# A change to a kernel

A Trainium2 kernel in Tile for eight cores. Each change is traced through the code before it is run; then its result is given, and at the end why.

## The inputs

From the reference program:

~~~python
D_MODEL = 2048
BATCH = 1
SEQ = 512
DEPTH = 1
HEAD_DIM = 128
D_MIX = D_MODEL
GLA_HEADS = D_MIX // 2 // HEAD_DIM
GLA_DK = HEAD_DIM // 2
GLA_DV = HEAD_DIM
GLA_RANK = 16
GLA_TAU = 16.0
GLA_CHUNK = 64
FOX_HEADS = D_MIX // 4 // HEAD_DIM
FOX_BLOCK = 128
MEM_HEADS = 4
MEM_TOKENS = 256
N_OUT_HEADS = GLA_HEADS + FOX_HEADS + MEM_HEADS
D_FF = 4 * D_MODEL
EPS = 1e-6
kernel_name = "hymba_gla_fox_memory_layer"
_drawn_inputs = setup_float32
def setup_float32(seed: int = 0) -> dict:
    key = jax.random.key(0)
    ks = jax.random.split(key, 20)
    n = jax.random.normal
    d_in = sum(_in_widths())
    return {
        "x": n(ks[0], (BATCH, SEQ, D_MODEL), jnp.float32),
        "mem": n(ks[1], (BATCH, MEM_TOKENS, D_MODEL), jnp.float32),
        "attn_norm_g": 1.0 + 0.02 * n(ks[2], (D_MODEL,), jnp.float32),
        "w_in": n(ks[3], (D_MODEL, d_in), jnp.float32) * D_MODEL ** -0.5,
        "gla_a_w2": n(ks[4], (GLA_RANK, GLA_HEADS * GLA_DK), jnp.float32) * GLA_RANK ** -0.5,
        "gla_a_b": 0.5 * n(ks[5], (GLA_HEADS * GLA_DK,), jnp.float32),
        "fox_f_b": 3.0 + 0.5 * n(ks[6], (FOX_HEADS,), jnp.float32),
        "fox_q_norm_g": 1.0 + 0.02 * n(ks[7], (HEAD_DIM,), jnp.float32),
        "fox_k_norm_g": 1.0 + 0.02 * n(ks[8], (HEAD_DIM,), jnp.float32),
        "mem_norm_g": 1.0 + 0.02 * n(ks[9], (D_MODEL,), jnp.float32),
        "w_mem_kv": n(ks[10], (D_MODEL, 2 * MEM_HEADS * HEAD_DIM), jnp.float32) * D_MODEL ** -0.5,
        "mem_q_norm_g": 1.0 + 0.02 * n(ks[11], (HEAD_DIM,), jnp.float32),
        "mem_k_norm_g": 1.0 + 0.02 * n(ks[12], (HEAD_DIM,), jnp.float32),
        "out_norm_g": 1.0 + 0.02 * n(ks[13], (N_OUT_HEADS * HEAD_DIM,), jnp.float32),
        "w_out": n(ks[14], (N_OUT_HEADS * HEAD_DIM, D_MODEL), jnp.float32) * (N_OUT_HEADS * HEAD_DIM) ** -0.5,
        "mlp_norm_g": 1.0 + 0.02 * n(ks[15], (D_MODEL,), jnp.float32),
        "w_up": n(ks[16], (D_MODEL, D_FF), jnp.float32) * D_MODEL ** -0.5,
        "w_down": n(ks[17], (D_FF, D_MODEL), jnp.float32) * D_FF ** -0.5,
    }
def setup_float32(seed=0):
    import zlib
    import numpy as np
    out = dict(_drawn_inputs(seed))
    spreads = {}
    factors = {'attn_norm_g': 2.889,
     'fox_q_norm_g': 8.0,
     'fox_k_norm_g': 8.0,
     'mem_norm_g': 7.567,
     'mem_q_norm_g': 8.0,
     'mem_k_norm_g': 8.0,
     'out_norm_g': 5.206,
     'mlp_norm_g': 9.009}
    for name, (base, spread) in spreads.items():
        noise = np.random.default_rng([zlib.crc32(name.encode()), seed]).standard_normal(out[name].shape)
        drawn = base * np.exp(spread * noise) if base else spread * noise
        out[name] = __import__('jax').numpy.asarray(drawn.astype(out[name].dtype))
    for name, factor in factors.items():
        out[name] = (out[name] * factor).astype(out[name].dtype)
    return out
def setup_inputs():
    return {k: jnp.asarray(v).astype(jnp.bfloat16) for k, v in setup_float32(0).items()}
~~~

## The kernel

This version passes the check below.

~~~python
import numpy as np
import concourse.bass as bass
from concourse import mybir
BF = mybir.dt.bfloat16
F32 = mybir.dt.float32
U8 = mybir.dt.uint8
AF = mybir.ActivationFunctionType
ALU = mybir.AluOpType
AX = mybir.AxisListType
GROUP = [list(range(8))]
EPS = 1e-6
NEG = -1.0e30
def input_shard_spec():
    eight = ("core_a", "core_b", "hbm")
    return {"w_up": (None, eight), "w_down": (None, eight)}
def _tables():
    flags = np.zeros((8, 2), np.float32)
    thr = np.zeros((8, 512), np.float32)
    for c in range(8):
        fox = c < 4
        flags[c] = [float(fox), float(not fox)]
        thr[c] = np.arange(512) if fox else 255.0
    return flags, thr
def kernel(tc, ins, outs):
    import ml_dtypes
    nc = tc.nc
    bf16 = ml_dtypes.bfloat16
    out = outs[0]
    x = ins["x"][0]
    mem = ins["mem"][0]
    w_in = ins["w_in"].rearrange("(k p) c -> p k c", p=128)
    w_mkv = ins["w_mem_kv"].rearrange("(k p) c -> p k c", p=128)
    w_out = ins["w_out"].rearrange("(k p) c -> p k c", p=128)
    w_up = ins["w_up"].rearrange("(k p) c -> p k c", p=128)
    w_dn = ins["w_down"].rearrange("(r f p) c -> p f r c", p=128, r=8)
    flags_np, thr_np = _tables()
    per_core = np.zeros((8, 128, 6), np.float32)
    per_core[:, :, 0:2] = flags_np[:, None, :]
    per_core[:, :, 2:6] = thr_np.reshape(8, 4, 128).transpose(0, 2, 1)
    per_core_d = nc.inline_tensor(per_core, name="hy_core")
    ident_d = nc.inline_tensor(np.eye(128, dtype=np.float32).astype(bf16), name="hy_ident")
    tri_np = (np.arange(128)[:, None] <= np.arange(128)[None, :]).astype(np.float32)
    band_np = tri_np.astype(bf16)
    band_d = nc.inline_tensor(band_np, name="hy_band")
    jj, ii = np.meshgrid(np.arange(128), np.arange(128), indexing="ij")
    keep_np = ((jj // 32 == ii // 32) & (jj <= ii)).astype(np.uint8)
    keep_d = nc.inline_tensor(keep_np, name="hy_keep")
    pid = nc.sync.partition_id()
    pid_pool = nc.gpsimd.partition_id()
    is_mem = pid // 4
    import contextlib
    with contextlib.ExitStack() as st:
        cst = st.enter_context(tc.sbuf_pool(name="cst", bufs=1))
        big = st.enter_context(tc.sbuf_pool(name="big", bufs=1))
        wk = st.enter_context(tc.sbuf_pool(name="wk", bufs=1))
        ps = st.enter_context(tc.psum_pool(name="ps", bufs=6))
        pst = st.enter_context(tc.psum_pool(name="pst", bufs=2))
        def psum(shape, dt=F32, name="mm"):
            return ps.tile(shape, dt, name=name, tag="mm")
        def psum_t(shape, dt=BF, name="tr"):
            return pst.tile(shape, dt, name=name, tag="tr")
        nc.scalar.preload_act_table_set("natural_log_exp_and_others")
        st.enter_context(tc.manual_schedule(engines={mybir.EngineType.PE, mybir.EngineType.SP}))
        wz = wk.tile([128, 512], BF, name="wz", tag="sq")
        nc.vector.memset(wz[:], 0.0)
        pw = psum([128, 512], name="pw")
        def warm(n, pw):
            for _ in range(n):
                nc.tensor.matmul(pw[:], lhsT=wz[:, 0:128], rhs=wz[:], start=True, stop=True)
        warm(4, pw)
        pid_pe = nc.tensor.partition_id()
        koff = (pid_pe // 4) * 512
        warm(4, pw)
        def col(dst, start, n):
            nc.sync.dma_start(out=dst, in_=w_in[:, :, bass.ds(start, n)])
        def unit(name, shape, dt=BF, tag=None):
            return big.tile(shape, dt, name=name, tag=tag or name)
        grow = cst.tile([32, 128], BF, name="grow")
        ident = cst.tile([128, 128], BF, name="ident")
        w2 = cst.tile([16, 128], BF, name="w2")
        ab = cst.tile([128, 1], BF, name="ab")
        for hh in range(2):
            nc.gpsimd.dma_start(out=w2[:, hh * 64:hh * 64 + 64], in_=ins["gla_a_w2"][:, bass.ds(pid_pool * 64, 64)])
            nc.gpsimd.dma_start(out=ab[hh * 64:hh * 64 + 64, :], in_=ins["gla_a_b"][bass.ds(pid_pool * 64, 64)].unsqueeze(1))
        pcore = cst.tile([128, 6], F32, name="pcore")
        nc.gpsimd.dma_start(out=pcore[:], in_=per_core_d[bass.ds(pid_pool, 1), :, :].rearrange("o p c -> (o p) c"))
        fb4 = cst.tile([128, 1], BF, name="fb4")
        nc.gpsimd.dma_start(out=fb4[:], in_=ins["fox_f_b"][bass.ds(pid_pool % 4, 1)].unsqueeze(1).to_broadcast([128, 1]))
        band = cst.tile([128, 128], BF, name="band")
        keep = cst.tile([128, 128], U8, name="keep")
        xr01, xr23, mr01 = [unit(n, [128, 2, 2048]) for n in ("xr01", "xr23", "mr01")]
        xr = [xr01[:, 0], xr01[:, 1], xr23[:, 0], xr23[:, 1]]
        mr = [mr01[:, 0], mr01[:, 1]]
        wp = [unit(f"wp{i}", [128, 2, 16, 128]) for i in range(3)]
        wqk, wq_, wk_, wv_, wgg, wgf = [wp[i // 2][:, i % 2] for i in range(6)]
        wv3 = unit("wv3", [128, 16, 146])
        nc.sync.dma_start(out=xr[0], in_=x[0:128, :])
        nc.sync.dma_start(out=ident[:], in_=ident_d[:, :])
        nc.sync.dma_start(out=grow[0:16, :], in_=ins["attn_norm_g"].rearrange("(k p) -> k p", p=128))
        nc.sync.dma_start(out=grow[16:32, :], in_=ins["mem_norm_g"].rearrange("(k p) -> k p", p=128))
        for b in range(1, 3):
            nc.sync.dma_start(out=xr[b], in_=x[b * 128:(b + 1) * 128, :])
        for kk in range(2):
            nc.sync.dma_start(out=xr[3][:, kk * 1024:(kk + 1) * 1024], in_=x[384:512, kk * 1024:(kk + 1) * 1024])
        for k in (0, 4, 8, 12):
            for i in range(2):
                nc.sync.dma_start(out=wqk[:, k:k + 4, i * 64:i * 64 + 64], in_=w_in[:, k:k + 4, bass.ds(pid * 64 + i * 512, 64)])
        for k in (0, 8):
            nc.sync.dma_start(out=wq_[:, k:k + 8, :], in_=w_in[:, k:k + 8, bass.ds(3088 + pid * 128 + is_mem * 1540, 128)])
        col(wv3[:, :, 128:144], 3072, 16)
        col(wv3[:, :, 144:145], 5136 + (pid % 4), 1)
        for k in (0, 8):
            nc.sync.dma_start(out=wv3[:, k:k + 8, 0:128], in_=w_in[:, k:k + 8, bass.ds(1024 + pid * 128, 128)])
        flags, thr = pcore[:, 0:2], pcore[:, 2:6]
        for b in range(2):
            nc.sync.dma_start(out=mr[b], in_=mem[b * 128:(b + 1) * 128, :])
        hg4 = cst.tile([128, 4], BF, name="hg4")
        for i, n in enumerate(["fox_q_norm_g", "mem_q_norm_g", "fox_k_norm_g", "mem_k_norm_g"]):
            nc.sync.dma_start(out=hg4[:, i:i + 1], in_=ins[n][:].unsqueeze(1))
        with tc.If(pid < 4) as cmp:
            for k in (0, 8):
                nc.sync.dma_start(out=wk_[:, k:k + 8, :], in_=w_in[:, k:k + 8, bass.ds(3600 + pid * 128, 128)])
            col(wv_, 4112 + pid * 128, 128)
        with cmp.Else():
            for k in (0, 8):
                nc.sync.dma_start(out=wk_[:, k:k + 8, :], in_=w_mkv[:, k:k + 8, bass.ds((pid % 4) * 128, 128)])
            nc.sync.dma_start(out=wv_, in_=w_mkv[:, :, bass.ds(512 + (pid % 4) * 128, 128)])
        nc.sync.dma_start(out=band[:], in_=band_d[:, :])
        nc.sync.dma_start(out=keep[:], in_=keep_d[:, :])
        gout = cst.tile([128, 256], BF, name="gout")
        og_g = ins["out_norm_g"]
        nc.sync.dma_start(out=gout[:, 0:128], in_=og_g[bass.ds(pid * 128, 128)].unsqueeze(0).to_broadcast([128, 128]))
        nc.sync.dma_start(out=gout[:, 128:256], in_=og_g[bass.ds(1024 + pid * 128, 128)].unsqueeze(0).to_broadcast([128, 128]))
        col(wgg, 2048 + pid * 128, 128)
        col(wgf, 4624 + pid * 128 + is_mem * 516, 128)
        wo = unit("wo", [128, 16, 256])
        for kb in range(0, 16, 8):
            nc.sync.dma_start(out=wo[:, kb:kb + 8, :], in_=w_out[:, kb:kb + 8, bass.ds(pid * 256, 256)])
        xow = cst.tile([128, 4, 256], BF, name="xow")
        nc.sync.dma_start(out=xow[:], in_=x.rearrange("(b p) d -> p b d", p=128)[:, :, bass.ds(pid * 256, 256)])
        gmc = cst.tile([128, 2], BF, name="gmc")
        for i in range(2):
            nc.sync.dma_start(out=gmc[:, i:i + 1], in_=ins["mlp_norm_g"][bass.ds(pid * 256 + i * 128, 128)].unsqueeze(1))
        wu = unit("wu", [128, 16, 1024])
        for k in [2 * r + i for i in range(2) for r in range(8)][:13]:
            nc.sync.dma_start(out=wu[:, k, :], in_=w_up[:, k, :])
        identf = cst.tile([128, 128], F32, name="identf")
        eps = cst.tile([128, 1], F32, name="eps")
        nc.vector.memset(eps[:], EPS)
        onesb = cst.tile([128, 128], BF, name="onesb")
        nc.vector.memset(onesb[:], 1.0)
        xT = big.tile([128, 16, 1024], BF, name="xT")
        A = cst.tile([128, 4, 128], BF, name="A")
        iot = cst.tile([128, 512], F32, name="iot")
        nc.gpsimd.iota(iot[:], pattern=[[1, 512]], base=0, channel_multiplier=0,
                       allow_small_or_imprecise_dtypes=True)
        rst = cst.tile([128, 8, 64], F32, name="rst")
        nc.gpsimd.memset(rst[:], 1.0)
        nc.gpsimd.memset(rst[:, :, 0:1], 0.0)
        u45 = unit("u45", [128, 2048], F32, "wd3")
        Crow = u45[:, 1536:2048]
        bias = [u45[:, 0:256], u45[:, 256:512], u45[:, 512:896], u45[:, 896:1408]]
        NB = [256, 256, 384, 512]
        for b in range(4):
            nc.gpsimd.tensor_scalar(out=bias[b], in0=iot[:, 0:NB[b]], scalar1=thr[:, b:b + 1], scalar2=NEG, op0=ALU.is_gt, op1=ALU.mult)
        gT = cst.tile([128, 32], F32, name="gT")
        pg = psum_t([128, 32], BF, "pg")
        nc.tensor.transpose(pg[:], grow[:], ident[0:32, 0:32])
        nc.vector.tensor_copy(gT[:], pg[:])
        nc.vector.tensor_copy(identf[:], ident[:])
        ss = cst.tile([128, 8], F32, name="ss")
        junk = wk.tile([128, 2048], BF, name="junk", tag="PT")
        def transposed(src, kk, bank):
            pt = bank([128, 8, 128], BF)
            for k8 in range(8):
                k = kk * 8 + k8
                nc.tensor.transpose(pt[:, k8, :], src[:, k * 128:(k + 1) * 128], ident[:])
            return pt
        def gained(pt, c0, g0, kk, eng, lo=0, hi=8):
            if eng == "v":
                nc.vector.tensor_tensor(
                    out=xT[:, kk * 8 + lo:kk * 8 + hi, c0:c0 + 128], in0=pt[:, lo:hi],
                    in1=gT[:, g0 + kk * 8 + lo:g0 + kk * 8 + hi].unsqueeze(2).to_broadcast([128, hi - lo, 128]), op=ALU.mult)
            else:
                for k8 in range(lo, hi):
                    k = kk * 8 + k8
                    nc.scalar.activation(out=xT[:, k, c0:c0 + 128], in_=pt[:, k8, :], func=AF.Copy,
                                         scale=gT[:, g0 + k:g0 + k + 1])
        def transpose_half(src, c0, g0, kk, eng, bank=psum_t):
            gained(transposed(src, kk, bank), c0, g0, kk, eng)
        def rsqrt_mean(dst, src, d):
            nc.scalar.activation(out=dst, in_=src, func=AF.Ln, scale=1.0 / d, bias=eps[0:src.shape[0], :])
            nc.scalar.activation(out=dst, in_=dst, func=AF.Exp, scale=-0.5)
        def proj(p, w, moving, k0=0, k1=16):
            for k in range(k0, k1):
                nc.tensor.matmul(p[:], lhsT=w[:, k, :], rhs=moving(k), start=(k == 0), stop=(k == 15))
        xmov = lambda k: xT[:, k, 0:512]
        smov = lambda k: xT[:, k, bass.ds(koff, 512)]
        def m_block(b, kk, eng):
            transpose_half(mr[b], 512 + b * 128, 16, kk, eng, psum)
        def square(src, col, eng):
            if eng == "s":
                nc.scalar.activation(out=junk[:], in_=src, func=AF.Square, accum_out=ss[:, col:col + 1])
            else:
                nc.vector.scalar_tensor_tensor(out=junkv[:], in0=src, scalar=1.0, in1=src, op0=ALU.mult, op1=ALU.mult,
                                               accum_out=ss[:, col:col + 1])
        gab = cst.tile([128, 4, 16], BF, name="gab")
        ffc_t = cst.tile([128, 4], F32, name="ffc")
        ffc = ffc_t[:]
        vg = cst.tile([128, 4, 128], BF, name="vg")
        rx = cst.tile([128, 4], F32, name="rx")
        def gv_mm(p, b, k0, k1):
            for k in range(k0, k1):
                nc.tensor.matmul(p[:], lhsT=xT[:, k, b * 128:(b + 1) * 128], rhs=wv3[:, k, 0:145],
                                 start=(k == 0), stop=(k == 15))
        def gv_block(b, p=None):
            if p is None:
                p = psum([128, 145])
                gv_mm(p, b, 0, 8)
            gv_mm(p, b, 8, 16)
            nc.vector.tensor_scalar(out=gab[:, b, :], in0=p[:, 128:144], scalar1=rx[:, b:b + 1], scalar2=None, op0=ALU.mult)
            nc.vector.tensor_scalar(out=ffc_t[:, b:b + 1], in0=p[:, 144:145], scalar1=rx[:, b:b + 1], scalar2=None, op0=ALU.mult)
            nc.scalar.activation(out=vg[:, b, :], in_=p[:, 0:128], func=AF.Copy, scale=rx[:, b:b + 1])
        gq = cst.tile([128, 2], F32, name="gq")
        g2 = cst.tile([128, 2], F32, name="g2")
        for i in range(2):
            nc.gpsimd.tensor_scalar(out=gq[:, i:i + 1], in0=hg4[:, 2 * i:2 * i + 1], scalar1=flags[:, 0:1], scalar2=None, op0=ALU.mult)
            nc.gpsimd.tensor_scalar(out=g2[:, i:i + 1], in0=hg4[:, 2 * i + 1:2 * i + 2], scalar1=flags[:, 1:2], scalar2=None, op0=ALU.mult)
        nc.gpsimd.tensor_tensor(out=gq[:], in0=gq[:], in1=g2[:], op=ALU.add)
        nc.gpsimd.tensor_scalar(out=gq[:, 0:1], in0=gq[:, 0:1], scalar1=128.0 ** -0.5, scalar2=None, op0=ALU.mult)
        abf = cst.tile([128, 1], F32, name="abf")
        nc.gpsimd.tensor_copy(abf[:], ab[:])
        fbf = cst.tile([128, 1], F32, name="fbf")
        nc.gpsimd.tensor_copy(fbf[:], fb4[:])
        qsc = cst.tile([128, 1], F32, name="qsc")
        nc.gpsimd.memset(qsc[0:64, :], 0.125)
        nc.gpsimd.memset(qsc[64:128, :], 1.0)
        sgn = cst.tile([128, 1], F32, name="sgn")
        nc.gpsimd.memset(sgn[0:64, :], 1.0 / 16.0)
        nc.gpsimd.memset(sgn[64:128, :], -1.0 / 16.0)
        Bl = cst.tile([128, 8], F32, name="Bl")
        nc.gpsimd.memset(Bl[0:64, :], 0.0)
        nc.gpsimd.memset(ss[:, 6:8], 0.0)
        kt = cst.tile([64, 2, 8, 2, 32], BF, name="kt")
        nc.gpsimd.memset(kt[:, 1, :, 1, :], 0.0)
        kh = cst.tile([128, 4, 2, 64], BF, name="kh")
        nc.gpsimd.memset(kh[:], 0.0)
        ae = cst.tile([128, 2, 4], F32, name="ae")
        aeb = cst.tile([128, 2, 4, 128], BF, name="aeb")
        u23 = unit("u23", [128, 4, 512], F32, "xr23")
        u01 = unit("u01", [128, 4, 512], F32, "xr01")
        def norm_floor(i, src):
            nc.gpsimd.tensor_scalar(out=ae[:, i, :], in0=src, scalar1=EPS / 16.0, scalar2=128.0 * EPS * EPS, op0=ALU.mult, op1=ALU.add)
            nc.gpsimd.tensor_copy(aeb[:, i], ae[:, i, :].unsqueeze(2).to_broadcast([128, 4, 128]))
        def raw_square(p, tag):
            sq = wk.tile([128, 512], BF, name="sq", tag=tag)
            nc.scalar.activation(out=sq[:], in_=p[:], func=AF.Square)
            return sq
        def raw_norm_sum(sq, i):
            p2 = psum([128, 512])
            nc.tensor.matmul(p2[:], lhsT=onesb[:], rhs=sq[:], start=True, stop=False)
            for b in range(4):
                nc.tensor.matmul(p2[:, b * 128:(b + 1) * 128], lhsT=aeb[:, i, b, :], rhs=ident[:], start=False, stop=(b == 3))
            return p2
        def scaled(p, g, rr, name):
            qn = cst.tile([128, 512], BF, name=name)
            nc.vector.scalar_tensor_tensor(out=qn[:], in0=p[:], scalar=g, in1=rr[:], op0=ALU.mult, op1=ALU.mult)
            return qn
        with tc.manual_schedule(engines={mybir.EngineType.DVE, mybir.EngineType.Activation}):
            transpose_half(xr[0], 0, 0, 0, "v", psum)
            pair = [psum([128, 4, 256], BF, "pair") for _ in range(2)]
            for b in range(2):
                for k8 in range(8):
                    nc.tensor.transpose(pair[k8 // 4][:, k8 % 4, b * 128:b * 128 + 128], xr[b][:, 1024 + k8 * 128:1152 + k8 * 128], ident[:])
                if b == 0:
                    transpose_half(xr[1], 128, 0, 0, "v", psum)
            for k8 in range(8):
                nc.scalar.activation(out=xT[:, 8 + k8, 0:256], in_=pair[k8 // 4][:, k8 % 4, :], func=AF.Copy,
                                     scale=gT[:, 8 + k8:9 + k8])
            transpose_half(xr[2], 256, 0, 0, "v", psum)
            late2 = transposed(xr[2], 1, psum)
            last0 = transposed(xr[3], 0, psum)
            gained(last0, 384, 0, 0, "v", 0, 4)
            gained(late2, 256, 0, 1, "v", 0, 4)
            gained(last0, 384, 0, 0, "s", 4, 8)
            gained(late2, 256, 0, 1, "s", 4, 8)
            transpose_half(xr[3], 384, 0, 1, "v", psum)
            nc.gpsimd.memset(xT[:, :, 768:1024], 0.0)
            nc.gpsimd.memset(A[:], 0.0)
            junkv = unit("junkv", [128, 2048], BF, "oA0")
            for b in range(4):
                square(xr[b], b, "ssvv"[b])
            rsqrt_mean(rx[:], ss[:, 0:4], 2048)
            norm_floor(0, ss[:, 0:4])
            pqk = psum([128, 512])
            warm(1, pqk)
            proj(pqk, wqk, xmov)
            pq = psum_t([128, 512], F32, "pq")
            proj(pq, wq_, xmov, 0, 8)
            proj(pq, wq_, xmov, 8, 16)
            sqq = raw_square(pq, "sq")
            rb = wk.tile([128, 4, 128], F32, name="rb")
            nc.vector.tensor_copy(rb[:], rx[:].unsqueeze(2).to_broadcast([128, 4, 128]))
            pr = psum([128, 512])
            for b in range(4):
                nc.tensor.transpose(pr[:, b * 128:(b + 1) * 128], rb[:, b, :], identf[:])
            Rx = cst.tile([128, 512], F32, name="Rx")
            nc.scalar.copy(Rx[:], pr[:])
            QK = u23[:, 0]
            nc.vector.scalar_tensor_tensor(out=QK, in0=pqk[:], scalar=qsc[:], in1=Rx[:], op0=ALU.mult, op1=ALU.mult)
            pg2 = [psum([128, 145]) for _ in range(2)]
            for b in range(2):
                gv_mm(pg2[b], b, 0, 8)
            gv_block(0, pg2[0])
            square(mr[0], 4, "s")
            gv_block(1, pg2[1])
            square(mr[1], 5, "s")
            m_block(0, 0, "v")
            m_block(0, 1, "v")
            gv_block(2)
            m_block(1, 0, "v")
            m_block(1, 1, "s")
            gv_block(3)
            pk = psum([128, 512])
            proj(pk, wk_, smov, 0, 2)
            pga = psum_t([16, 512], BF, "pga")
            for b in range(4):
                nc.tensor.transpose(pga[:, b * 128:(b + 1) * 128], gab[:, b, :], ident[:])
            gaT = cst.tile([16, 512], BF, name="gaT")
            nc.vector.tensor_copy(gaT[:], pga[:])
            t4 = wk.tile([128, 4], F32, name="lst4")
            lf = cst.tile([128, 4], F32, name="lf")
            nc.scalar.activation(out=t4[:], in_=ffc, func=AF.Abs, bias=fbf[:])
            nc.scalar.activation(out=t4[:], in_=t4[:], func=AF.Exp, scale=-1.0)
            nc.scalar.activation(out=t4[:], in_=t4[:], func=AF.Ln, bias=1.0)
            nc.vector.tensor_scalar(out=lf[:], in0=ffc, scalar1=fbf[:], scalar2=0.0, op0=ALU.add, op1=ALU.min)
            p2q = raw_norm_sum(sqq, 0)
            rrq = wk.tile([128, 512], F32, name="rr", tag="rr")
            nc.scalar.activation(out=rrq[:], in_=p2q[:], func=AF.Ln, scale=1.0 / 128)
            nc.scalar.activation(out=rrq[:], in_=rrq[:], func=AF.Exp, scale=-0.5)
            lfh = cst.tile([128, 4], BF, name="lfh")
            lfl = cst.tile([128, 4], BF, name="lfl")
            nc.vector.tensor_tensor(out=lf[:], in0=lf[:], in1=t4[:], op=ALU.subtract)
            nc.vector.tensor_scalar(out=lf[:], in0=lf[:], scalar1=flags[:, 0:1], scalar2=None, op0=ALU.mult)
            nc.vector.tensor_copy(lfh[:], lf[:])
            nc.vector.tensor_tensor(out=lfl[:], in0=lf[:], in1=lfh[:], op=ALU.subtract)
            lfb = wk.tile([128, 2, 4, 128], BF, name="lfb")
            nc.gpsimd.tensor_copy(lfb[:, 0], lfh[:].unsqueeze(2).to_broadcast([128, 4, 128]))
            nc.gpsimd.tensor_copy(lfb[:, 1], lfl[:].unsqueeze(2).to_broadcast([128, 4, 128]))
            proj(pk, wk_, smov, 2, 6)
            pz = psum([128, 512])
            nc.tensor.matmul(pz[:], lhsT=w2[:], rhs=gaT[:], start=True, stop=True)
            proj(pk, wk_, smov, 6, 12)
            la = u23[:, 1]
            t = wk.tile([128, 512], F32, name="lst")
            nc.scalar.activation(out=t[:], in_=pz[:], func=AF.Abs, bias=abf[:])
            nc.scalar.activation(out=t[:], in_=t[:], func=AF.Exp, scale=-1.0)
            nc.scalar.activation(out=t[:], in_=t[:], func=AF.Ln, bias=1.0)
            qn = scaled(pq, gq[:, 0:1], rrq, "qn")
            nc.vector.tensor_scalar(out=la, in0=pz[:], scalar1=abf[:], scalar2=0.0, op0=ALU.add, op1=ALU.min)
            nc.vector.tensor_tensor(out=la, in0=la, in1=t[:], op=ALU.subtract)
            pc = psum([128, 512])
            for b in range(4):
                for hl in range(2):
                    nc.tensor.matmul(pc[:, b * 128:b * 128 + 128], lhsT=lfb[:, hl, b, :], rhs=band[:],
                                     start=(b == 0 and hl == 0), stop=(b == 3 and hl == 1))
            proj(pk, wk_, smov, 12, 16)
            nc.scalar.copy(Crow[:, 0:128], pc[:, 0:128])
            skk = raw_square(pk, "vT")
            for b in range(1, 4):
                nc.scalar.activation(out=Crow[:, b * 128:b * 128 + 128], in_=pc[:, b * 128:b * 128 + 128], func=AF.Identity,
                                     bias=Crow[:, b * 128 - 1:b * 128])
            rkv = cst.tile([128, 4], F32, name="rkv")
            sk4 = cst.tile([128, 4], F32, name="sk4")
            nc.gpsimd.tensor_scalar(out=rkv[:], in0=ss[:, 4:8], scalar1=flags[:, 1:2], scalar2=None, op0=ALU.mult)
            nc.gpsimd.tensor_scalar(out=sk4[:], in0=ss[:, 0:4], scalar1=flags[:, 0:1], scalar2=None, op0=ALU.mult)
            nc.gpsimd.tensor_tensor(out=sk4[:], in0=sk4[:], in1=rkv[:], op=ALU.add)
            norm_floor(1, sk4[:])
            def gate_mm(w, b, p, k0=0, k1=16):
                for k in range(k0, k1):
                    nc.tensor.matmul(p, lhsT=xT[:, k, b * 128:(b + 1) * 128], rhs=w[:, k, :], start=(k == 0), stop=(k == 15))
            def sigmoid(dst, src):
                nc.scalar.activation(out=dst, in_=src, func=AF.Exp, scale=-1.0)
                nc.scalar.activation(out=dst, in_=dst, func=AF.Ln, bias=1.0)
                nc.scalar.activation(out=dst, in_=dst, func=AF.Exp, scale=-1.0)
            ssum = cst.tile([128, 4], F32, name="ssum")
            PT = wk.tile([128, 4, 512], BF, name="PT")
            P = [wk.tile([128, NB[b]], BF, name=f"P{b}") for b in range(4)]
            so = cst.tile([128, 2, 4], F32, name="so")
            fo = cst.tile([128, 2, 4], F32, name="fo")
            junk2 = wk.tile([128, 128], BF, name="junk2")
            og = [cst.tile([128, 4, 128], BF, name=f"og{j}") for j in range(2)]
            oT = [cst.tile([128, 512], BF, name=f"oT{j}") for j in range(2)]
            hs = wk.tile([128, 4, 128], F32, name="hs", tag="qs")
            sg = wk.tile([128, 4, 128], F32, name="sg", tag="rr")
            h1 = wk.tile([128, 4, 128], F32, name="h1", tag="lfb")
            AG = "R p c -> S p R c"
            def half(t, th):
                return t[:, :, th * 256:(th + 1) * 256]
            def gate_one(b):
                nc.vector.tensor_scalar(out=h1[:, b], in0=pgf[b][:], scalar1=rx[:, b:b + 1], scalar2=-44.0, op0=ALU.mult, op1=ALU.max)
            def gate_sig(b):
                sigmoid(h1[:, b], h1[:, b])
            def gain_one(b):
                nc.vector.tensor_tensor(out=h1[:, b], in0=h1[:, b], in1=gout[:, 128:256], op=ALU.mult)
            pl = {}
            def scores(b):
                pl[b] = psum([128, NB[b]], name="pl")
                nc.tensor.matmul(pl[b][:], lhsT=qn[:, b * 128:(b + 1) * 128], rhs=kn[:, 0:NB[b]], start=True, stop=True)
            def softmax(b):
                Lg = wk.tile([128, NB[b]], F32, name="L", tag=("rb", "lfb2", "rr2", "L")[b])
                nm = wk.tile([128, 1], F32, name="nm", tag=f"nm{b}")
                nc.vector.tensor_tensor_reduce(out=Lg[:], in0=pl[b][:], in1=bias[b], scale=-1.0, scalar=3.0e38,
                                               op0=ALU.add, op1=ALU.min, accum_out=nm[:])
                nc.scalar.activation(out=P[b][:], in_=Lg[:], func=AF.Exp, scale=-1.0, bias=nm[:], accum_out=ssum[:, b:b + 1])
            def probs_mm(b):
                pp = psum_t([128, 4, 128])
                for j in range(NB[b] // 128):
                    nc.tensor.transpose(pp[:, j, :], P[b][:, j * 128:(j + 1) * 128], ident[:])
                return pp
            def probs_evac(b, pp):
                nb = NB[b] // 128
                nc.vector.tensor_copy(PT[:, 0:nb, b * 128:(b + 1) * 128], pp[:, 0:nb, :])
            pgg = [psum([128, 2, 128], name="pgg")]
            gate_mm(wgg, 0, pgg[0][:, 0])
            p2k = raw_norm_sum(skk, 1)
            gate_mm(wgg, 1, pgg[0][:, 1])
            pgg.append(psum([128, 2, 128], name="pgg"))
            gate_mm(wgg, 2, pgg[1][:, 0])
            gate_mm(wgg, 3, pgg[1][:, 1])
            Bc = u23[:, 2].rearrange("p (c t) -> p c t", c=8)
            nc.vector.tensor_tensor_scan(out=u23[:, 2], data0=rst[:].rearrange("p c t -> p (c t)"),
                                         data1=la, initial=0.0, op0=ALU.mult, op1=ALU.add)
            nc.vector.tensor_copy(Bl[64:128, :], Bc[64:128, :, 63])
            B32 = u23[:, 2].rearrange("p (c s t) -> p (c s) t", c=8, s=2)
            D1 = u01[:, 0].rearrange("p (a t) -> p a t", a=16)
            D2 = u01[:, 1].rearrange("p (a t) -> p a t", a=8)
            D3 = u23[:, 3, 0:256].rearrange("p (a t) -> p a t", a=8)
            E1 = u01[:, 2].rearrange("p (a t) -> p a t", a=16)
            E2 = u01[:, 3].rearrange("p (a t) -> p a t", a=8)
            E3 = u23[:, 3, 256:512].rearrange("p (a t) -> p a t", a=8)
            QKc = u23[:, 0].rearrange("p (c s t) -> p c s t", c=8, s=2)
            qt = cst.tile([64, 512], BF, name="qt")
            P2 = cst.tile([128, 512], BF, name="P2")
            decb = cst.tile([64, 64, 7], F32, name="decb", tag="rst")
            dec = cst.tile([64, 8], F32, name="dec")
            def decayed_mask(b):
                nc.gpsimd.tensor_tensor(out=bias[b], in0=bias[b], in1=Crow[:, 0:NB[b]], op=ALU.subtract)
            with tc.manual_schedule(engines={mybir.EngineType.Pool}):
                nc.vector.tensor_tensor(out=D1, in0=B32, in1=B32[:, :, 15:16].to_broadcast([128, 16, 32]), op=ALU.subtract)
                nc.vector.tensor_scalar(out=D1, in0=D1, scalar1=-1280.0, scalar2=1280.0, op0=ALU.max, op1=ALU.min)
                nc.gpsimd.tensor_tensor(out=D2, in0=Bc, in1=Bl[:].unsqueeze(2).to_broadcast([128, 8, 64]), op=ALU.subtract)
                nc.vector.tensor_tensor(out=D3[64:128], in0=Bc[64:128, :, 0:32],
                                        in1=Bc[64:128, :, 47:48].to_broadcast([64, 8, 32]), op=ALU.subtract)
                for b in range(2):
                    nc.vector.tensor_scalar(out=hs[:, b], in0=pgg[0][:, b], scalar1=rx[:, b:b + 1], scalar2=None, op0=ALU.mult)
                decayed_mask(0)
                decayed_mask(1)
                nc.gpsimd.memset(decb[:, :, 0:1], 0.0)
                rrk = wk.tile([128, 512], F32, name="rr", tag="rr2")
                nc.scalar.activation(out=rrk[:], in_=p2k[:], func=AF.Ln, scale=1.0 / 128)
                nc.scalar.activation(out=E1, in_=D1, func=AF.Exp, scale=sgn[:])
                nc.scalar.activation(out=rrk[:], in_=rrk[:], func=AF.Exp, scale=-0.5)
                nc.scalar.activation(out=E2, in_=D2, func=AF.Exp, scale=sgn[:])
                nc.scalar.activation(out=E3[64:128], in_=D3[64:128], func=AF.Exp, scale=-1.0 / 16.0)
                nc.scalar.activation(out=dec[:], in_=Bc[0:64, :, 63], func=AF.Exp, scale=1.0 / 16.0)
                nc.vector.tensor_tensor(out=qt[:], in0=u23[0:64, 0], in1=u01[0:64, 2], op=ALU.mult)
                kn = scaled(pk, gq[:, 1:2], rrk, "kn")
                nc.vector.tensor_tensor(out=P2[:], in0=QK, in1=u01[:, 3], op=ALU.mult)
                nc.vector.tensor_tensor(out=kt[:, 0].rearrange("p c s t -> p (c s t)"), in0=u23[64:128, 0], in1=u01[64:128, 2], op=ALU.mult)
                decayed_mask(2)
                nc.gpsimd.tensor_copy(decb[:, :, 1:7], dec[:, 1:7].unsqueeze(1).to_broadcast([64, 64, 6]))
                nc.gpsimd.tensor_tensor(out=kt[:, 1, :, 0, :], in0=QKc[64:128, :, 0, :], in1=E3[64:128], op=ALU.mult)
                for b in range(2, 4):
                    nc.scalar.activation(out=hs[:, b], in_=pgg[b // 2][:, b % 2], func=AF.Copy, scale=rx[:, b:b + 1])
                nc.gpsimd.tensor_scalar(out=hs[:], in0=hs[:], scalar1=-44.0, scalar2=None, op0=ALU.max)
                decayed_mask(3)
                scores(0)
                scores(1)
                scores(2)
                scores(3)
                pkh = psum_t([128, 4, 64])
                for b in range(4):
                    nc.tensor.transpose(pkh[:, b, :], P2[64:128, b * 128:(b + 1) * 128], ident[64:128, 64:128])
                pv = psum([128, 512], name="pv")
                proj(pv, wv_, smov, 0, 2)
                for par in range(2):
                    nc.scalar.copy(kh[par * 64:par * 64 + 64, :, par, :], pkh[par * 64:par * 64 + 64])
                for b in range(3):
                    softmax(b)
                sigmoid(sg[:], hs[:])
                pkv = [psum([64, 64, 7], name="pkv") for _ in range(2)]
                for c in range(7):
                    for vh in range(2):
                        nc.tensor.matmul(pkv[vh][:, :, c], lhsT=kh[:, c // 2, c % 2, :],
                                         rhs=vg[:, c // 2, vh * 64:vh * 64 + 64], start=True, stop=True)
                pA = [psum([128, 4, 128], name="pA") for _ in range(2)]
                for s in range(2):
                    for b in range(4):
                        nc.tensor.matmul(pA[s][:, b, :], lhsT=kt[:, s, 2 * b:2 * b + 2].rearrange("p c s t -> p (c s t)"),
                                         rhs=qt[:, b * 128:(b + 1) * 128], start=True, stop=True)
                St = cst.tile([64, 2, 64, 7], BF, name="St")
                for vh in range(2):
                    nc.vector.tensor_tensor_scan(out=St[:, vh].rearrange("p v c -> p (v c)"), data0=decb[:].rearrange("p v c -> p (v c)"),
                                                 data1=pkv[vh][:].rearrange("p v c -> p (v c)"), initial=0.0, op0=ALU.mult, op1=ALU.add)
                nc.gpsimd.tensor_tensor(out=hs[:], in0=hs[:], in1=gout[:, 0:128].unsqueeze(1).to_broadcast([128, 4, 128]), op=ALU.mult)
                nc.gpsimd.tensor_tensor(out=sg[:], in0=sg[:], in1=hs[:], op=ALU.mult)
            nc.vector.copy_predicated(A[:], keep[:].unsqueeze(1).to_broadcast([128, 4, 128]), pA[0][:])
            for c0 in (0, 64):
                nc.vector.tensor_copy(A[c0:c0 + 32, :, c0 + 32:c0 + 64], pA[1][c0:c0 + 32, :, c0 + 32:c0 + 64])
            softmax(3)
            proj(pv, wv_, smov, 2, 8)
            for b in range(2):
                probs_evac(b, probs_mm(b))
            proj(pv, wv_, smov, 8, 12)
            va = cst.tile([128, 4, 128], BF, name="va")
            def values():
                pvt = psum_t([128, 4, 128])
                for b in range(4):
                    nc.tensor.transpose(pvt[:, b, :], vT[:, b * 128:(b + 1) * 128], ident[:])
                nc.vector.tensor_tensor(out=va[:], in0=pvt[:], in1=rkv[:].unsqueeze(2).to_broadcast([128, 4, 128]), op=ALU.mult)
            def attend(th):
                pa = psum([128, 2, 128], name="pa")
                for b in (2 * th, 2 * th + 1):
                    nb = NB[b] // 128
                    for j in range(nb):
                        nc.tensor.matmul(pa[:, b % 2, :], lhsT=PT[:, j, b * 128:(b + 1) * 128], rhs=va[:, j, :],
                                         start=(j == 0), stop=(j == nb - 1))
                return pa
            def head_squares(pa, th):
                for b in (2 * th, 2 * th + 1):
                    nc.scalar.activation(out=junk2[:], in_=pa[:, b % 2, :], func=AF.Square, accum_out=so[:, 1, b:b + 1])
            def head_floor(th):
                sl = slice(2 * th, 2 * th + 2)
                f = fo[:, 1, sl]
                nc.vector.scalar_tensor_tensor(out=f, in0=ssum[:, sl], scalar=128.0 * EPS, in1=ssum[:, sl], op0=ALU.mult, op1=ALU.mult)
                nc.vector.tensor_tensor(out=f, in0=f, in1=so[:, 1, sl], op=ALU.add)
            def head_root(th):
                f = fo[:, 1, 2 * th:2 * th + 2]
                nc.scalar.activation(out=f, in_=f, func=AF.Ln, scale=1.0 / 128)
                nc.scalar.activation(out=f, in_=f, func=AF.Exp, scale=-0.5)
            def gated(pa, th):
                for b in (2 * th, 2 * th + 1):
                    nc.vector.scalar_tensor_tensor(out=og[1][:, b], in0=pa[:, b % 2, :], scalar=fo[:, 1, b:b + 1], in1=h1[:, b],
                                                   op0=ALU.mult, op1=ALU.mult)
            po = psum([128, 4, 128], name="po")
            for b in range(4):
                for r0, n in ((0, 64), (64, 64)) if b == 0 else ((0, 128),):
                    nc.tensor.matmul(po[r0:r0 + n, b, :], lhsT=A[:, b, r0:r0 + n], rhs=vg[:, b, :], start=True, stop=(n == 64 and r0 == 0))
                for par in range(2):
                    c = 2 * b + par
                    for vh in range(2):
                        if c:
                            nc.tensor.matmul(po[par * 64:par * 64 + 64, b, vh * 64:vh * 64 + 64],
                                             lhsT=P2[0:64, c * 64:c * 64 + 64], rhs=St[:, vh, :, c - 1],
                                             start=False, stop=(vh == 1))
            for b in range(4):
                nc.scalar.activation(out=junk2[:], in_=po[:, b, :], func=AF.Square, accum_out=so[:, 0, b:b + 1])
            rsqrt_mean(fo[:, 0, :], so[:, 0, :], 128)
            for b in range(2, 4):
                probs_evac(b, probs_mm(b))
            proj(pv, wv_, smov, 12, 16)
            vT = wk.tile([128, 512], BF, name="vT", tag="sq")
            nc.scalar.copy(vT[:], pv[:])
            rsqrt_mean(rkv[:], sk4[:], 2048)
            for b in range(4):
                nc.vector.scalar_tensor_tensor(out=og[0][:, b], in0=po[:, b, :], scalar=fo[:, 0, b:b + 1], in1=sg[:, b],
                                               op0=ALU.mult, op1=ALU.mult)
            pgf = [psum([128, 128], name="pgf") for _ in range(2)]
            gate_mm(wgf, 0, pgf[0][:], 0, 13)
            values()
            gate_mm(wgf, 0, pgf[0][:], 13, 16)
            ph = {}
            def warm_w_out(th):
                for i in range(2):
                    ph[i, th] = psum([128, 256], name="ph")
                    for b in range(2):
                        nc.tensor.matmul(ph[i, th][:, b * 128:(b + 1) * 128], lhsT=xow[:, 2 * th + b, i * 128:(i + 1) * 128],
                                         rhs=ident[:], start=(b == 0), stop=False)
            def w_out_part(i, th, j):
                for r in range(8):
                    nc.tensor.matmul(ph[i, th][:], lhsT=wo[:, j * 8 + r, i * 128:(i + 1) * 128],
                                     rhs=oA[j][:, r, th * 256:(th + 1) * 256], start=False, stop=(j == 1 and r == 7))
            oA = [unit(f"oA{j}", [128, 8, 512]) for j in range(2)]
            with tc.collective(replica_groups=GROUP, shared_outs=[oA[0][:], oA[1][:]], sems=4) as cc:
                sm = cc.sems
                def send_attended(th):
                    pt = psum_t([128, 256])
                    for b in (2 * th, 2 * th + 1):
                        nc.tensor.transpose(pt[:, (b % 2) * 128:(b % 2) * 128 + 128], og[1][:, b, :], ident[:])
                    nc.vector.tensor_copy(oT[1][:, th * 256:(th + 1) * 256], pt[:])
                    inc = cc.remote_dma_broadcast_einops(half(oA[1], th), oT[1][:, th * 256:(th + 1) * 256], remote_sem=sm[1 + 2 * th], repeat=AG)
                    cc.wait_inc(sm[1 + 2 * th], inc, acquire=[half(oA[1], th)])
                pt = psum_t([128, 512])
                for b in range(4):
                    nc.tensor.transpose(pt[:, b * 128:(b + 1) * 128], og[0][:, b, :], ident[:])
                for th in range(2):
                    ts = slice(th * 256, th * 256 + 256)
                    nc.scalar.copy(oT[0][:, ts], pt[:, ts])
                    inc = cc.remote_dma_broadcast_einops(half(oA[0], th), oT[0][:, ts], remote_sem=sm[2 * th], repeat=AG)
                    cc.wait_inc(sm[2 * th], inc, acquire=[half(oA[0], th)])
                gate_mm(wgf, 1, pgf[1][:])
                gate_one(0)
                gate_sig(0)
                pa = [attend(th) for th in range(2)]
                head_squares(pa[0], 0)
                gate_one(1)
                gate_sig(1)
                nc.vector.tensor_copy(wu[:, 11:16:2, 0], oT[0][:, 256:259])
                for k in (11, 13, 15):
                    nc.sync.dma_start(out=wu[:, k, :], in_=w_up[:, k, :])
                pgf += [psum([128, 128], name="pgf") for _ in range(2)]
                gate_mm(wgf, 2, pgf[2][:])
                gate_mm(wgf, 3, pgf[3][:])
                gain_one(0)
                head_floor(0)
                head_root(0)
                head_squares(pa[1], 1)
                gain_one(1)
                gate_one(2)
                gate_sig(2)
                gated(pa[0], 0)
                head_floor(1)
                head_root(1)
                gate_one(3)
                gate_sig(3)
                warm_w_out(0)
                send_attended(0)
                gain_one(2)
                gain_one(3)
                gated(pa[1], 1)
                w_out_part(0, 0, 0)
                w_out_part(1, 0, 0)
                warm_w_out(1)
                send_attended(1)
                w_out_part(0, 1, 0)
                w_out_part(1, 1, 0)
        hT = cst.tile([128, 2, 512], BF, name="hT", tag="Rx")
        hsq = wk.tile([128, 2, 512], BF, name="hsq", tag="rb")
        late = unit("late", [128, 16384], BF, "xT")
        hA = [late[:, i * 4096:(i + 1) * 4096].rearrange("p (r t) -> p r t", r=8) for i in range(2)]
        gmf = cst.tile([128, 2], F32, name="gmf")
        nc.gpsimd.tensor_copy(gmf[:], gmc[:])
        ssl = cst.tile([128, 4], F32, name="ssl")
        ssA = cst.tile([128, 8, 4], F32, name="ssA")
        h = cst.tile([128, 2, 512], BF, name="h", tag="aeb")
        hq = unit("hq", [128, 4, 2, 128], F32, "wo")
        wd = [unit(f"wd{g}", [128, 2, 8, 256], BF, f"wp{g}" if g < 3 else "wd3") for g in range(4)]
        def load_wd(g, after):
            nc.vector.tensor_copy(wd[g][:, :, 0, 0], after)
            for f in range(2):
                nc.sync.dma_start(out=wd[g][:, f], in_=w_dn[:, 2 * g + f])
        with tc.collective(replica_groups=GROUP, shared_outs=[hA[0], hA[1]], sems=4) as cc:
            sm = cc.sems
            for th in range(2):
                ts = slice(th * 256, (th + 1) * 256)
                for i in range(2):
                    w_out_part(i, th, 1)
                    nc.vector.tensor_scalar(out=hT[:, i, ts], in0=ph[i, th][:], scalar1=gmf[:, i:i + 1], scalar2=None, op0=ALU.mult)
                    inc = cc.remote_dma_broadcast_einops(half(hA[i], th), hT[:, i, ts], remote_sem=sm[2 * th + i], repeat=AG)
                    cc.wait_inc(sm[2 * th + i], inc, acquire=[half(hA[i], th)])
                    nc.scalar.activation(out=hsq[:, i, ts], in_=ph[i, th][:], func=AF.Square)
                for i in range(2):
                    nc.scalar.copy(h[:, i, ts], ph[i, th][:])
        load_wd(0, hT[:, 1, 510:512])
        uA = [late[:, 8192:12288], late[:, 12288:16384]]
        uA += [unit(f"uA{k}", [128, 4096], BF, t)[:] for k, t in enumerate(("oA0", "oA1", "xr01", "xr23", "mr01", "wv3"))]
        uA = [t.rearrange("p (r f t) -> p r f t", r=8, f=2) for t in uA]
        us = [cst.tile([128, 2, 256], BF, name=f"us{k}", tag=t)
              for k, t in enumerate(("vg", "A", "gaT", "qt", "P2", "kn", "qn", "va"))]
        with tc.collective(replica_groups=GROUP, shared_outs=uA + [ssA[:]], sems=9) as cc:
            sm = cc.sems
            def row_sums():
                pss = psum_t([128, 4], F32)
                for b in range(4):
                    for i in range(2):
                        nc.tensor.matmul(pss[:, b:b + 1], lhsT=hsq[:, i, b * 128:(b + 1) * 128], rhs=onesb[:, 0:1],
                                         start=(i == 0), stop=(i == 1))
                nc.vector.tensor_copy(ssl[:], pss[:])
                inc = cc.remote_dma_broadcast_einops(ssA[:], ssl[:], remote_sem=sm[8], repeat=AG)
                cc.wait_inc(sm[8], inc, acquire=[ssA[:]])
            def own_columns(i):
                pt = psum_t([128, 4, 128], name="phq")
                for b in range(4):
                    nc.tensor.transpose(pt[:, b, :], h[:, i, b * 128:(b + 1) * 128], ident[:])
                nc.scalar.copy(hq[:, :, i, :], pt[:])
            def up_part(p, th, f, i):
                for r in range(8):
                    nc.tensor.matmul(p[:], lhsT=wu[:, 2 * r + i, f * 128:(f + 1) * 128],
                                     rhs=hA[i][:, r, th * 256:(th + 1) * 256],
                                     start=(i == 0 and r == 0), stop=(i == 1 and r == 7))
            for th in range(2):
                pu = {}
                for f in range(8):
                    slot = th * 4 + f // 2
                    for ff in (range(4) if th == 0 and f == 0 else [f]):
                        if ff not in pu:
                            pu[ff] = psum([128, 256], name="pu")
                            up_part(pu[ff], th, ff, 0)
                    up_part(pu[f], th, f, 1)
                    rl = wk.tile([128, 256], F32, name=f"rl{f % 2}", tag=("sq", "vT")[f % 2])
                    nc.scalar.activation(out=rl[:], in_=pu[f][:], func=AF.Relu)
                    nc.vector.tensor_tensor(out=us[slot][:, f % 2], in0=rl[:], in1=rl[:], op=ALU.mult)
                    if f % 2:
                        inc = cc.remote_dma_broadcast_einops(uA[slot].rearrange("p r f t -> p r (f t)"),
                                                             us[slot][:].rearrange("p f t -> p (f t)"),
                                                             remote_sem=sm[slot], repeat=AG)
                        cc.wait_inc(sm[slot], inc, acquire=[uA[slot]])
                    if th == 0 and f == 2:
                        row_sums()
                    if th == 0 and f in (4, 6):
                        own_columns(f // 2 - 2)
                    if th == 0 and f in (1, 3, 5):
                        load_wd((f + 1) // 2, us[slot][:, 1, 254:256])
        r2 = cst.tile([128, 4], F32, name="r2")
        nc.vector.reduce_sum(out=r2[:], in_=ssA[:].rearrange("p r b -> p b r"), axis=AX.X)
        nc.vector.tensor_scalar(out=r2[:], in0=r2[:], scalar1=1.0 / 2048, scalar2=EPS, op0=ALU.mult, op1=ALU.add)
        nc.vector.reciprocal(r2[:], r2[:])
        Fb = unit("F", [128, 4, 2048], BF, "wu")
        fin = [cst.tile([128, 256], BF, name=f"fin{b}", tag=t) for b, t in enumerate(("kh", "kt", "St", "finx"))]
        with tc.collective(replica_groups=GROUP, shared_outs=[Fb[:]], sems=7) as cc:
            sm = cc.sems
            for b in range(4):
                p = psum([128, 256], name="py")
                for g in range(4):
                    for r in range(8):
                        for f in range(2):
                            nc.tensor.matmul(p[:], lhsT=uA[(b // 2) * 4 + g][:, r, f, (b % 2) * 128:(b % 2) * 128 + 128],
                                             rhs=wd[g][:, f, r, :], start=(g == 0 and r == 0 and f == 0),
                                             stop=(g == 3 and r == 7 and f == 1))
                nc.vector.scalar_tensor_tensor(out=fin[b][:], in0=p[:], scalar=r2[:, b:b + 1],
                                               in1=hq[:, b].rearrange("p i c -> p (i c)"), op0=ALU.mult, op1=ALU.add)
                for p0, n, s in [(0, 128, b)] if b < 3 else [(32 * q, 32, 3 + q) for q in range(4)]:
                    part = Fb[p0:p0 + n, b, :]
                    inc = cc.remote_dma_broadcast_einops(part, fin[b][p0:p0 + n, :], remote_sem=sm[s], repeat="R p c -> S p (R c)")
                    cc.wait_inc(sm[s], inc, acquire=[part])
                    nc.sync.dma_start(out=out[0, b * 128 + p0:b * 128 + p0 + n, :], in_=part)
~~~

## The check

Each version is built for the chip and then run in the instruction-level simulator with its race detector on. The run must end, and the outputs must be finite and agree with the reference within bounds. A version can fail by a data race, a semaphore race, a deadlock, NaN or inf, wrong values, a read of memory that it has not written, or a refusal by the build. The simulator fills memory that was never written with NaN and refuses most reads of bytes that still belong to an earlier tile. Tile gives a tile its slot at its first write; tiles of one tag take their slots in the order in which the code first writes them, while other ready work may be reordered; a deadlock over slots is found when the kernel is built.

## Change 1, to the kernel above

~~~diff
--- before.py
+++ after.py
@@ -196,8 +196,25 @@
                 nc.tensor.matmul(p[:], lhsT=w[:, k, :], rhs=moving(k), start=(k == 0), stop=(k == 15))
         xmov = lambda k: xT[:, k, 0:512]
         smov = lambda k: xT[:, k, bass.ds(koff, 512)]
-        def m_block(b, kk, eng):
-            transpose_half(mr[b], 512 + b * 128, 16, kk, eng, psum)
+        def transposed_into(pt, src, kk):
+            for k8 in range(8):
+                k = kk * 8 + k8
+                nc.tensor.transpose(pt[:, k8, :], src[:, k * 128:(k + 1) * 128], ident[:])
+        def key_step(mem_part, fox_part, b):
+            pt = [psum([128, 8, 128], BF, "mt") for _ in range(2)] if b is not None else []
+            with tc.If(pid_pe < 4) as cmp:
+                for k in range(*fox_part):
+                    nc.tensor.matmul(pk[:], lhsT=wk_[:, k, :], rhs=xT[:, k, 0:512], start=(k == 0), stop=(k == 15))
+            with cmp.Else():
+                if b is not None:
+                    for kk in range(2):
+                        transposed_into(pt[kk], mr[b], kk)
+                else:
+                    for k in range(*mem_part):
+                        n = 512 if k == 0 else 256
+                        nc.tensor.matmul(pk[:, 0:n], lhsT=wk_[:, k, :], rhs=xT[:, k, 512:512 + n], start=(k == 0), stop=(k == 15))
+            for kk in range(len(pt)):
+                gained(pt[kk], 512 + b * 128, 16, kk, "vv" [kk] if b == 0 else "vs"[kk])
         def square(src, col, eng):
             if eng == "s":
                 nc.scalar.activation(out=junk[:], in_=src, func=AF.Square, accum_out=ss[:, col:col + 1])
@@ -315,14 +332,10 @@
             square(mr[0], 4, "s")
             gv_block(1, pg2[1])
             square(mr[1], 5, "s")
-            m_block(0, 0, "v")
-            m_block(0, 1, "v")
             gv_block(2)
-            m_block(1, 0, "v")
-            m_block(1, 1, "s")
             gv_block(3)
             pk = psum([128, 512])
-            proj(pk, wk_, smov, 0, 2)
+            key_step(0, (0, 5), 0)
             pga = psum_t([16, 512], BF, "pga")
             for b in range(4):
                 nc.tensor.transpose(pga[:, b * 128:(b + 1) * 128], gab[:, b, :], ident[:])
@@ -347,10 +360,10 @@
             lfb = wk.tile([128, 2, 4, 128], BF, name="lfb")
             nc.gpsimd.tensor_copy(lfb[:, 0], lfh[:].unsqueeze(2).to_broadcast([128, 4, 128]))
             nc.gpsimd.tensor_copy(lfb[:, 1], lfl[:].unsqueeze(2).to_broadcast([128, 4, 128]))
-            proj(pk, wk_, smov, 2, 6)
+            key_step(1, (5, 9), 1)
             pz = psum([128, 512])
             nc.tensor.matmul(pz[:], lhsT=w2[:], rhs=gaT[:], start=True, stop=True)
-            proj(pk, wk_, smov, 6, 12)
+            key_step((0, 7), (9, 13), None)
             la = u23[:, 1]
             t = wk.tile([128, 512], F32, name="lst")
             nc.scalar.activation(out=t[:], in_=pz[:], func=AF.Abs, bias=abf[:])
@@ -364,7 +377,7 @@
                 for hl in range(2):
                     nc.tensor.matmul(pc[:, b * 128:b * 128 + 128], lhsT=lfb[:, hl, b, :], rhs=band[:],
                                      start=(b == 0 and hl == 0), stop=(b == 3 and hl == 1))
-            proj(pk, wk_, smov, 12, 16)
+            key_step((7, 16), (13, 16), None)
             nc.scalar.copy(Crow[:, 0:128], pc[:, 0:128])
             skk = raw_square(pk, "vT")
             for b in range(1, 4):
~~~

### Trace

1. The hunks in order.
 - Hunk 1: `m_block` goes. `transposed_into` and `key_step` come in. Names touched: `pk`, `wk_`, `mr`, `xT`, two `"mt"` tiles of tag `mm`, and register `pid_pe`.
 - Hunk 2: the four `m_block` calls go. `proj(pk, wk_, smov, 0, 2)` becomes `key_step(0, (0, 5), 0)`.
 - Hunk 3: `proj(.., 2, 6)` becomes `key_step(1, (5, 9), 1)`. `proj(.., 6, 12)` becomes `key_step((0, 7), (9, 13), None)`.
 - Hunk 4: `proj(.., 12, 16)` becomes `key_step((7, 16), (13, 16), None)`.

2. Arguments and names. In the first two calls `mem_part` is the integer 0 or 1. Would `range(*mem_part)` fail on it? That line stands under the `else` of `if b is not None`, and b is 0 and 1 there, so it is never evaluated. `pk` is a name of the enclosing function, assigned by `pk = psum([128, 512])` one line before the first call. `pid_pe` is made by `nc.tensor.partition_id()`, and both branches hold only `nc.tensor` instructions, so the condition register is on the right engine. `psum([128, 8, 128], BF, "mt")` is 8*128*2 = 2048 bytes per partition, one bank, as the removed blocks used. Closed.

3. Contraction on cores 0-3. The ranges are (0,5), (5,9), (9,13), (13,16): 5+4+4+3 = 16 matmuls. start is at k=0 and stop at k=15, each over 512 columns of `xT[:, k, 0:512]`. Between them PE writes other tiles (`pga`, `p2q`, `pz`, `pc`), which occupy other banks while `pk` is live, so no other `first_mm` clears its bits. The sum is the same as the old `smov` with koff 0.

4. Contraction on cores 4-7. The ranges are (0,7) and (7,16): 7+9 = 16. At k=0, n=512 reads columns 512:1024 with start, which writes all 512 columns of `pk`. At k=1, 7 and 15, n=256 reads 512:768 and adds to columns 0:256. Are columns 256:512 then short of 15 terms? `nc.gpsimd.memset(xT[:, :, 768:1024], 0.0)` makes every one of those terms zero. The stop lands on half the columns only; the Trainium skill's PSUM page says `last_mm` has no observable effect. The values are right and every column of `pk` is written before `raw_square(pk, "vT")`.

5. Order of the memory columns on cores 4-7. The first matmul over 512:768 is in the third `key_step`. The `gained` calls for b=0 and b=1 precede it in the code; they write all sixteen k of 512:640 and 640:768. The dependency of PE on DVE and ACT through `xT` is one that Tile tracks. The later `proj(pv, wv_, smov, ...)` reads the same columns, also afterwards.

6. Slots of tag `mm`, six of them. In code order around the change the first writes are: two `pg2`, gv(2), gv(3), `pk`, mt0, mt1, `p2q`, mt2, mt3, `pz`, `pc`. With `pk` held, mt0, mt1, `p2q`, mt2 and mt3 fill the other five. Could `pz` wait for ever? It needs mt0 back, which is freed by the DVE `gained` of b=0. That follows the gv evacuations and waits only on PE work already placed ahead of `pz`. `pc` then needs a slot such as mt1's, freed the same way. On ACT, the read of mt3 stands after `rrq` and before the Abs of `pz`. No cycle is visible. `pga` is on tag `tr`, beside `pq`, within two slots.

7. Engine order for the second `gained` pair. DVE does mt2 after `lfl`, whose inputs come from `ffc` and ACT's `t4`; neither waits on the PE matmul of `pz`. This closes too.

8. Who writes the `mt` tiles? The only writers are
 `transposed_into(pt[kk], mr[b], kk)`
 inside `with cmp.Else():`. On cores 4-7, b=0, kk=0: eight transposes fill `pt[0][:, 0..7, :]`, and kk=1 fills `pt[1]`. On cores 0-3 the PE runs the If side instead, five matmuls into `pk`, and not one byte of `pt[0]` or `pt[1]` is written.

9. Who reads them? After both branches, at the indentation of the function body, stands
 `for kk in range(len(pt)): gained(pt[kk], 512 + b * 128, 16, kk, ...)`.
 `pt` has two elements whenever b is not None, a build-time value, so the DVE and ACT reads are issued unconditionally, on all eight cores. On core 0, for b=0, DVE runs `tensor_tensor` with `in0=pt[:, 0:8]`, all 2048 bytes of a bank in which no instruction of this tile has run.

10. Does that bank hold something allowed? All six `mm` slots have been used before: `pw`, the x transposes, `pair`, `late2`, `last0`, `pqk`, `pr`, `pg2` and the gv blocks. So on core 0 the bytes are those of an earlier tile, such as a gv block or a transposed x block; the part beyond a [128, 145] fp32 tile's 580 bytes would belong to a still older tile.

11. Is the read harmless because its result is dead? On cores 0-3 `gained` writes `xT[:, :, 512:768]`. After the change `key_step` reads 0:512 there and `smov` has koff 0, so nothing consumes those columns and no output value would change. But the check refuses the read itself, whether or not its result is used: this read of bytes that still belong to an earlier tile fails the run. The removed `m_block` had the transposes on every core, so the old form had no such read.

12. Could both branches count as the writer? The build sees a write in program order and so gives the slot and the wait. That orders the read after the conditional block, so it is neither a race nor a hang; it does not put data in the bank on cores 0-3. How the builder treats a tile first written in one branch is not shown.

13. Weighing. The sums, columns, slots and names all come out right for both groups of cores. The one fault is the unconditional `gained` of `mt` tiles that only cores 4-7 fill. It occurs on cores 0-3 on every schedule, at the first `key_step`, before any output. The forecast is a refused read of another tile's data. The remaining chance of a pass is that ownership follows the built slot and not the executed write, in which case the dead columns would hide it.

Verdict before the run: it reads memory that it has not written, or goes out of bounds (chance of passing: 10 in 100).

### Result

The version was refused by the build.

~~~text
bass_rust.AddressConflictError: PSUM address conflict at byte 4096: tile mt_509 [4096:6144); writes=['I-517', 'I-518', 'I-519', 'I-520', 'I-521', 'I-522', 'I-523', 'I-524'], release=['I-1948'] overlaps tile mm_508 [4096:6144); writes=['I-512', 'I-513', 'I-514', 'I-515', 'I-516', 'I-569', 'I-570', 'I-571', 'I-572', 'I-601', 'I-602', 'I-603', 'I-604', 'I-605', 'I-606', 'I-607', 'I-608', 'I-609', 'I-610', 'I-611', 'I-630', 'I-631', 'I-632', 'I-633', 'I-634', 'I-635', 'I-636', 'I-637', 'I-638', 'I-639', 'I-640', 'I-641'], release=['I-1947'], and both can be live at once: neither is done with these bytes (a tile released, other memory past its last access) before every write of the other, as ordered by dependencies, and they are not in branches that exclude each other (end(v) does not precede start(succ)). Other memory read before any write counts as live from the program start. To fix, place
~~~

## Trying a fix

The message puts mt_509 and mm_508 both at PSUM 4096:6144, neither finished before the other's writes. Its 8 writes I-517..I-524 are the transposes of one `mt` tile. The 32 writes of mm_508, beginning I-512..I-516, match `pk`: 5+4+4+3 in the If arms and 7+9 in the Else arms. So `pk` is first written in one arm and `mt` in the other; likely each arm took the same free slot. `gained` reads `mt` after the join and `pk` gathers terms until the last `key_step`, so exclusive arms do not save them. The change moved both first writes into arms. Steps 8 to 11 found the `mt` half, which an unwritten bank on cores 0-3 would still break. The repair can write `pk` and every byte of all four `mt` tiles before the branch, on every core. DVE and ACT read in common code, so the transposes belong there too.

~~~diff
--- before.py
+++ after.py
@@ -203,12 +203,11 @@
         def key_step(mem_part, fox_part, b):
             pt = [psum([128, 8, 128], BF, "mt") for _ in range(2)] if b is not None else []
+            for kk in range(len(pt)):
+                transposed_into(pt[kk], mr[b], kk)
             with tc.If(pid_pe < 4) as cmp:
                 for k in range(*fox_part):
                     nc.tensor.matmul(pk[:], lhsT=wk_[:, k, :], rhs=xT[:, k, 0:512], start=(k == 0), stop=(k == 15))
-            with cmp.Else():
-                if b is not None:
-                    for kk in range(2):
-                        transposed_into(pt[kk], mr[b], kk)
-                else:
+            if b is None:
+                with cmp.Else():
                     for k in range(*mem_part):
                         n = 512 if k == 0 else 256
@@ -336,4 +335,5 @@
             gv_block(3)
             pk = psum([128, 512])
+            nc.tensor.matmul(pk[:], lhsT=onesb[:], rhs=xT[:, 0, 0:512], start=True, stop=True)
             key_step(0, (0, 5), 0)
             pga = psum_t([16, 512], BF, "pga")
~~~

`pk` and the `mt` tiles now have their first writes outside the branches, so no arm chooses their slots, and all eight cores fill what `gained` reads. The extra product in `pk` is overwritten by k=0 with start, over 512 columns in either arm. Slots stay at six: `pz` and `pc` can follow `mt` tiles freed by DVE. The risks are the partial-width accumulation, how the build handles a tile accumulated in several conditional blocks, and a branch without an Else. Chance of passing: 80 in 100.

The patched version passed the check.

The run confirms the patch as a whole; neither hunk was tested alone, and the patched version was not run on a chip. It cures the placement and the unfilled read. It gives up one part: cores 0-3 run the memory transposes again, while separate projections and the 256-column products on cores 4-7 remain. "The transposes belong there too" goes too far: by the message's rule a first write of zeros to every byte before the branch would also give the `mt` tiles a common slot, and it would fill what cores 0-3 read.

## Why change 1 failed

The message gives the rule: two tiles may share bytes only if one is done with them before every write of the other, as ordered by dependencies, or if they sit in branches that exclude each other. A use after the join takes a tile out of the second case. Before the change no arm protected these lines or had to: `m_block` and `proj` wrote both tiles in common code.

On a chip. The build refuses this version, so no program exists and nothing reaches a chip.

The trace in hindsight. Step 6 went wrong. It counted `mm` slots in a straight line, "with `pk` held, mt0, mt1 ...", as if `pk = psum([128, 512])` took the slot before the conditional. Asking in which arm each tile is first written, and where each is last used, shows tiles that live past the join without a placement common to both arms.

Step 12 came to that place and left it: "The build sees a write in program order and so gives the slot". Steps 8 and 9 found a true second fault of the same lines, the read on cores 0-3 of `mt` tiles never written there. The build stopped before that read, so it was not run. The patched version has no such read, since the transposes fill the tiles on every core.

Step 13's "one fault" was one too few, and its claim that the slots come out right rests on step 6. Step 10 rests on it too: in the refused placement the bytes of one `mt` tile would hold, on cores 0-3, the partial sums of `pk` and not those of an earlier tile.

To carry over. When a change moves a tile's first write into an If or Else arm, check every tile that outlives the join. A first write before the conditional gives it a place common to both arms; without one, a tile first written in the other arm may be placed on its bytes.
